# A change to a kernel

A Trainium2 kernel in raw Bass. Each change is traced through the code before it is run; then its result is given, and at the end why.

## The inputs

From the reference program:

~~~python
D_MODEL = 1024
BATCH = 1
SEQ = 512
DEPTH = 1
DEC_BATCH = 8
DEC_SEQ = 16
PAST_LEN = 256
CHUNK = 64
N_META = 16
META_CHUNK = -1
Q_BLOCK = 128
D_CONV = D_MODEL
CONV_W = 3
N_HEADS = 8
D_QK = 64
D_V = 2 * D_QK
D_ATTN = N_HEADS * D_V
PROJ_SIZES = (D_CONV, D_CONV, D_CONV, N_HEADS * 2 * D_QK, N_HEADS * 2 * D_QK, D_ATTN, D_MODEL, D_MODEL)
PROJ_SPLITS = (D_CONV, 2 * D_CONV, 3 * D_CONV, 3 * D_CONV + N_HEADS * 2 * D_QK, 3 * D_CONV + N_HEADS * 4 * D_QK, 3 * D_CONV + N_HEADS * 4 * D_QK + D_ATTN, 3 * D_CONV + N_HEADS * 4 * D_QK + D_ATTN + D_MODEL)
D_PROJ = 3 * D_CONV + N_HEADS * 4 * D_QK + D_ATTN + 2 * D_MODEL
N_GROUPS = 4
EXP_PER_GROUP = 8
N_EXPERTS = N_GROUPS * EXP_PER_GROUP
TOP_K_INNER = 2
D_EXPERT = D_MODEL // 4
ALPHA = (2.0 * DEPTH) ** 0.25
BETA = (8.0 * DEPTH) ** -0.25
LN_EPS = 1e-5
RMS_EPS = 1e-5
kernel_name = 'hybrid_conv_diffattn_hmoe_stream_step'
_drawn_inputs = setup_inputs
def setup_inputs(seed: int = 0) -> dict:
    key = jax.random.key(seed)
    ks = jax.random.split(key, 24)
    nrm = jax.random.normal
    f32 = jnp.float32
    return {
        'x_prompt': nrm(ks[0], (BATCH, SEQ, D_MODEL), f32),
        'x_sample': nrm(ks[1], (DEC_BATCH, DEC_SEQ, D_MODEL), f32),
        'cache_k': nrm(ks[2], (DEPTH, DEC_BATCH, N_META + PAST_LEN, N_HEADS, 2 * D_QK), f32),
        'cache_v': nrm(ks[3], (DEPTH, DEC_BATCH, N_META + PAST_LEN, N_HEADS, D_V), f32),
        'state_conv': nrm(ks[4], (DEPTH, DEC_BATCH, CONV_W - 1, D_CONV), f32),
        'meta_tokens': nrm(ks[5], (N_META, D_MODEL), f32),
        'w_in': nrm(ks[6], (DEPTH, D_MODEL, D_PROJ), f32) * D_MODEL ** -0.5,
        'conv_w': nrm(ks[7], (DEPTH, CONV_W, D_CONV), f32) * CONV_W ** -0.5,
        'lambda_qk': nrm(ks[8], (DEPTH, 4, D_QK), f32) * 0.1,
        'subln_g': 1.0 + 0.02 * nrm(ks[9], (DEPTH, D_V), f32),
        'w_branch': nrm(ks[10], (DEPTH, 2, D_CONV, D_MODEL), f32) * D_CONV ** -0.5,
        'w_out': nrm(ks[11], (DEPTH, D_MODEL, D_MODEL), f32) * (D_MODEL ** -0.5 * BETA),
        'ln1_g': 1.0 + 0.02 * nrm(ks[12], (DEPTH, D_MODEL), f32),
        'ln1_b': 0.02 * nrm(ks[13], (DEPTH, D_MODEL), f32),
        'w_group': nrm(ks[14], (DEPTH, D_MODEL, N_GROUPS), f32) * D_MODEL ** -0.5,
        'b_group': 0.01 * nrm(ks[15], (DEPTH, N_GROUPS), f32),
        'w_router': nrm(ks[16], (DEPTH, D_MODEL, N_EXPERTS), f32) * D_MODEL ** -0.5,
        'b_router': 0.01 * nrm(ks[17], (DEPTH, N_EXPERTS), f32),
        'w_gate_up': nrm(ks[18], (DEPTH, N_EXPERTS, D_MODEL, 2 * D_EXPERT), f32) * D_MODEL ** -0.5,
        'w_down': nrm(ks[19], (DEPTH, N_EXPERTS, D_EXPERT, D_MODEL), f32) * (D_EXPERT ** -0.5 * BETA),
        'ln2_g': 1.0 + 0.02 * nrm(ks[20], (DEPTH, D_MODEL), f32),
        'ln2_b': 0.02 * nrm(ks[21], (DEPTH, D_MODEL), f32),
    }
def setup_inputs(seed=0):
    import zlib
    import numpy as np
    out = dict(_drawn_inputs(seed))
    spreads = {}
    factors = {'subln_g': 6.148, 'b_group': 174.034, 'b_router': 8.0, 'ln2_g': 25.573, 'ln2_b': 23.831}
    for name, (base, spread) in spreads.items():
        noise = np.random.default_rng([zlib.crc32(name.encode()), seed]).standard_normal(out[name].shape)
        drawn = base * np.exp(spread * noise) if base else spread * noise
        out[name] = jnp.asarray(drawn.astype(out[name].dtype))
    for name, factor in factors.items():
        out[name] = (out[name] * factor).astype(out[name].dtype)
    return out
~~~

## The kernel

This version passes the check below. Parts that the changes do not touch are left out, as marked.

~~~python
from contextlib import ExitStack
import concourse.bass as bass
import numpy as np
from concourse import mybir
F32 = mybir.dt.float32
F32R = mybir.dt.float32r
U32 = mybir.dt.uint32
I32 = mybir.dt.int32
ALU = mybir.AluOpType
ACT = mybir.ActivationFunctionType
AX = mybir.AxisListType
P = 128
D = 1024
KT = D // P
META, SEQ, STREAMS, NEW, PAST = 16, 512, 8, 16, 256
SAMPLE = STREAMS * NEW
T = META + SEQ + SAMPLE
TOK = SEQ + SAMPLE
HALF = T // 2
TB = TOK // P
QB = SEQ // P
# ... lines 22 to 32 left out
SPARE = (2 * TOK) // (P + 1)
# ... lines 34 to 37 left out
UNITS = ["h", "cg", "bg", "gc", "ga", "k", "v", "q"]
NU = len(UNITS)
# ... lines 40 to 64 left out
def slab(nc, ctx, name, floats):
    base = (nc.sbuf_base + 31) // 32 * 32
    ctx.enter_context(nc.sbuf_tensor(name, [P, floats], F32))
    return lambda name, shape, dt, at: nc.alloc_sbuf_tensor_at(name, shape, dt, offset=base + 4 * at)
def project_and_attend(nc, d, keep):
    with ExitStack() as ctx:
        sb = lambda name, shape, dt=F32: ctx.enter_context(nc.sbuf_tensor(name, shape, dt))
        pb = lambda name, shape: ctx.enter_context(nc.psum_tensor(name, shape, F32))
        sem = lambda name: ctx.enter_context(nc.semaphore(name))
# ... lines 74 to 77 left out
        hi_place, lo_place = slab(nc, ctx, "hi_slab", 3 * 17 * P), slab(nc, ctx, "lo_slab", 3 * 9 * P + 2 * T + TOK)
        ya_hi, ya_lo = hi_place("ya_hi", [P, KT, TOK], F32R, 0), lo_place("ya_lo", [P, KT, TOK], F32R, 0)
        k_cache, v_cache = hi_place("k_cache", [P, 17, P], F32, 0), hi_place("v_cache", [P, 17, P], F32, 17 * P)
        kcT = hi_place("kcT", [P, 17 * P], F32, 34 * P)
        probT = lo_place("probT", [P, 2, 4 * P], F32, 0)
        at = 3 * 9 * P
        h_buf, u_buf, conv = (lo_place(*x) for x in (("h_buf", [P, T], F32, at), ("u_buf", [P, T], F32, at + T), ("conv", [P, TOK], F32, at + 2 * T)))
        u_hist = sb("u_hist", [P, STREAMS, NEW + 2])
        u_last = sb("u_last", [P, KT, 18])
        hist_T = sb("hist_T", [P, KT, 19])
        taps = hist_T[:, :, 16:19]
        gate = sb("gate", [P, 2, TOK])
        kT, vT, qT = sb("kT", [P, T]), sb("vT", [P, T]), sb("qT", [P, TOK])
        q_maps = sb("q_maps", [P, STREAMS, 32])
        k_rows, v_rows = sb("k_rows", [P, 6, P]), sb("v_rows", [P, 6, P])
        prob = sb("prob", [P, 2, META + SEQ])
        mix = sb("mix", [P, 2, META + SEQ])
        mixT, mixT_meta = keep["w_out_raw"][:].rearrange("p a b -> p (a b)").rearrange("p (t q) -> p t q", t=QB), sb("mixT_meta", [96, SEQ], F32R)
        v_meta, meta_mask = sb("v_meta", [96, P], F32R), sb("meta_mask", [P, 1])
        o_rows, row_scale = sb("o_rows", [P, 2, P]), sb("row_scale", [P, 2])
        neg_max, row_sum = sb("neg_max", [P, 2]), sb("row_sum", [P, 2])
        inv = sb("inv", [P, 4])
        lam = sb("lam", [P, 8])
        lam_in, lam_tmp = sb("lam_in", [P, 256]), sb("lam_tmp", [P, 64])
        x_rows = [buf[:, 8 * n:8 * n + 8, :].rearrange("p a b -> p (a b)") for buf in (k_cache, v_cache) for n in range(2)]
        x_rows.append(kcT[:, 0:D])
        meta_rows = kcT[0:META, D:2 * D]
# ... lines 105 to 111 stand in the diff
        meta_T = [bank_t[0:32, 384:512]] * (QB - 1) + [bank_s[0][0:32, 768:896]]
        bank_r = bank_s[1][:, 640:896]
        bank_n = bank_s[0][:, 640:768]
        ident = const[:, C_ID:C_ID + P]
        names = ["ident_in", "const_in", "meta_in", "state_in", "ones_ready", "lam_in_sem", "lam_sums", "lam_exp",
                 "turned", "turned_hi", "turned_lo", "meta_turned", "meta_hi", "meta_lo", "state_turned", "hist_done", "split_hi", "split_lo", "half_done", "hist_ready",
# ... lines 118 to 124 stand in the diff
        gate_stored = [sem("a_gate_stored0"), sem("a_gate_stored1")]
        gate_in = [sem("a_gate_in0"), sem("a_gate_in1")]
        evicted = [sem("a_evicted0"), sem("a_evicted1")]
        scores = [s["scores0"], s["scores1"]]
        max_ready = [s["max_ready0"], s["max_ready1"]]
        exp_done = [s["exp_done0"], s["exp_done1"]]
        block = ctx.enter_context(nc.Block())
        fill_t = lambda i, n: 10 * i - 8 + n
        fill_o = lambda i, n: 7 * i - 7 + n
        rows_t = lambda i, n: n if isinstance(i, int) and i == 0 else fill_t(i, T_ROWS + n)
        fill_s = lambda i, n: 5 * (i - 1) + n
        T_SAMPLE, T_PROMPT, T_ROWS = 3, 4, 8
        O_TURN, O_ROWS, O_SAMPLE, O_PROMPT, O_NORM = 2, 3, 4, 5, 6
        def turns(eng, body, second_branch):
            body(0, True, False)
            body(1, True, True)
            with eng.Fori(2, HEADS) as i:
                body(i, True, True)
            body(HEADS, False, True)
            second_branch(0, 0, False)
            second_branch(0, 1, False)
            with eng.Fori(1, KT // 2 - 1) as q:
                second_branch(q, 0, False)
                second_branch(q, 1, False)
            second_branch(KT // 2 - 1, 0, False)
            second_branch(KT // 2 - 1, 1, True)
        BRANCH = [NU * HEADS, NU * HEADS + KT]
        one = lambda t, x, cols=slice(0, TOK): t[:, bass.ds(x, 1), cols].rearrange("p a t -> p (a t)")
        def columns(u, half):
            first, w = (0, HALF) if UNITS[u] in ("h", "cg", "k", "v") else (META, TOK // 2)
# ... lines 155 to 158 left out
        def _(sp):
# ... lines 160 to 181 left out
            def body(i, units, attend):
                if not units:
# ... lines 184 to 186 left out
                for u, name in enumerate(UNITS):
                    n = NU * i + u
                    src = w_view[:, :, bass.ds(sp.snap(i * P + COL[name]) if not isinstance(i, int) else i * P + COL[name], P)]
                    wait(sp, s["split_lo"], n - 1)
                    if attend or u > 0:
                        sp.dma_start(w_raw[:, u % 2], src).then_inc(w_in_sem[u % 2], 16)
                    if u == 6:
                        for name, buf, done in (("cache_k", k_cache, "k_cache_in"), ("cache_v", v_cache, "v_cache_in")):
# ... lines 195 to 199 left out
                            else:
                                sp.wait_ge(s["o_full"], fill_o(i, O_ROWS) + 1)
# ... lines 202 to 205 left out
            sp.wait_ge(s["o_full"], fill_o(HEADS, O_PROMPT) + 1)
            for k in range(2):
                sp.dma_start(keep["w_out_raw"][:, k], d["w_out"][0, P * k:P * (k + 1), :]).then_inc(keep["w_out_in"][k], 16)
            sp.wait_ge(s["ya_lo_done"], KT)
# ... lines 210 to 217 left out
        def _(pe):
# ... lines 219 to 235 left out
            def warm(n):
                for _ in range(n):
                    pe.matmul(bank_o[:, 0:P], ones[:], ones[:], start=True, stop=True)
# ... lines 239 to 251 left out
            def unit(i, u, attend):
                n = NU * i + u
                pe.wait_ge(s["split_lo"], n + 1)
                first = u == 0 and not attend
                if u == 0 and attend:
                    pe.wait_ge(s["k_cache_in"], 48 * i)
                for half in range(2):
# ... lines 259 to 266 left out
                    for k in range(KT):
# ... lines 268 to 274 left out
                        if u == 0 and attend and (half, k) in CACHE_AT:
                            turn_cache(i, CACHE_AT[half, k])
            def branch_product(br, m, par):
                n = BRANCH[br] + m
                hi, lo, ready = ((x_hi, x_lo, s["yc_lo_done"]), (ya_hi, ya_lo, s["ya_lo_done"]))[br]
                pe.wait_ge(s["split_lo"], n + 1)
                def part(k, half):
                    cols = slice(TOK // 2 * half, TOK // 2 * (half + 1))
                    out = bank_u[half][:, 0:TOK // 2]
# ... lines 284 to 301 left out
            def turn_cache(i, f):
                if f % 2 == 0:
                    bank, full, free, n = bank_t, "t_full", "t_free", fill_t(i, f // 2)
                else:
                    bank, full, free, n = bank_o, "o_full", "o_free", fill_o(i, f // 2) + 1
# ... lines 307 to 310 left out
            def sample_scores(i):
                pe.wait_ge(s["q_maps_ready"], i)
                pe.wait_ge(s["t_free"], fill_t(i, 3))
                pe.wait_ge(s["o_free"], fill_o(i, 2) + 1)
                for g in range(2):
# ... lines 316 to 320 left out
                    pe.matmul(bank_s[g][:, 3 * P:4 * P], q_all, kT[:, META + SEQ:T], start=True, stop=True).then_inc(scores[g], 1)
            def sample_turn(i):
                pe.wait_ge(s["r_free"], 2 * i)
                for g, bank, full, free, n in ((0, bank_t, "t_full", "t_free", fill_t(i, T_SAMPLE)),
                                               (1, bank_o, "o_full", "o_free", fill_o(i, O_TURN) + 1)):
# ... lines 326 to 330 left out
            def sample_values(i):
                pe.wait_ge(s["v_cache_in"], 48 * i)
                pe.wait_ge(s["t_free"], fill_t(i, T_SAMPLE) + 1)
                pe.wait_ge(s["o_free"], fill_o(i, O_ROWS) + 1)
                for g in range(2):
                    cols = slice(P * g, P * (g + 1))
                    for t in range(OWN):
                        for j in range(4):
                            pe.matmul(bank_o[32 * j:32 * (j + 1), cols], probT[:, g, P * t + 32 * j:P * t + 32 * (j + 1)],
                                      v_cache[:, OWN * (4 * g + j) + t, :], start=(t == 0), stop=False)
                    pe.matmul(bank_o[:, cols], probT[:, g, 2 * P:3 * P], v_cache[:, 16, :], start=False, stop=False)
                    last = pe.matmul(bank_o[:, cols], probT[:, g, 3 * P:4 * P], v_rows[:, 4, :], start=False, stop=True)
                last.then_inc(s["o_full"], 1)
            def sample_merge(i):
                pe.wait_ge(s["o_free"], fill_o(i, O_SAMPLE) + 1)
                for g in range(2):
                    last = pe.matmul(bank_o[:, 0:P], o_rows[:, g, :], const[:, C_SPREAD + P * g:C_SPREAD + P * (g + 1)],
                                     start=(g == 0), stop=(g == 1))
                last.then_inc(s["o_full"], 1)
# ... lines 350 to 356 left out
                        last = pe.matmul(bank_s[m][:, 512:w], qT[r, P * b:P * (b + 1)], kT[r, 512:w], start=True, stop=True)
                    last.then_inc(scores[m], 1)
            def prompt_turn(i, b):
                pe.wait_ge(s["mix_ready"], 4 * (i - 1) + b + 1)
                pe.wait_ge(s["t_free"], fill_t(i, T_PROMPT + b))
                wait(pe, s["mix_meta_lo"], 4 * (i - 1) + b)
                for t in range(b + 1):
                    last = pe.transpose(bank_t[:, P * t:P * (t + 1)], mix[:, b % 2, META + P * t:META + P * (t + 1)], ident)
                pe.transpose(meta_T[b], mix[:, b % 2, 0:32], ident).then_inc(s["t_full"], 1)
            def prompt_values(i):
                pe.wait_ge(s["t_free"], fill_t(i, T_PROMPT + QB - 1) + 1)
                pe.wait_ge(s["mix_meta_copied"], 4 * i)
                pe.wait_ge(s["o_free"], fill_o(i, O_PROMPT) + 1)
                pe.wait_ge(s["v_meta_done"], i)
                pe.matmul(bank_o[:], v_meta[:], mixT_meta[:], start=True, stop=False)
                for t in range(QB):
                    last = pe.matmul(bank_o[:, P * t:SEQ], v_rows[:, t, :], mixT[:, t, P * t:SEQ], start=False, stop=(t == QB - 1))
                last.then_inc(s["o_full"], 1)
            def turn_rows(i, n):
                src, u = ((kT, 5), (vT, 6))[n]
                for half in range(2):
                    pe.wait_ge(evicted[half], NU * i + u + 1)
                wait(pe, s["t_free"], rows_t(i, n))
                for t in range(QB):
                    last = pe.transpose(bank_t[:, P * t:P * (t + 1)], src[:, META + P * t:META + P * (t + 1)], ident)
                last.then_inc(s["t_full"], 1)
# ... lines 383 to 392 stand in the diff
                    pe.wait_ge(evicted[half], NU * HEADS)
                    for k in range(4):
                        last = pe.transpose(bank_u[half][0:18, P * k:P * (k + 1)], u_last[:, 4 * half + k, :], ident)
                last.then_inc(s["last_turned"], 1)
            def body(i, units, attend):
                if not units:
                    turn_last()
                for u in range(NU):
                    if units:
                        unit(i, u, attend)
                    elif 1 <= u < 6:
                        branch_product(0, u, u % 2)
                    if attend:
                        if u == 0:
                            if not units:
                                pe.wait_ge(s["k_cache_in"], 48 * i)
                                for f in range(5):
                                    turn_cache(i, f)
                            sample_scores(i)
                            if not units:
                                pe.wait_ge(s["rows_copied"], 1)
                                branch_product(0, 0, 0)
                        if u == 1:
                            sample_turn(i)
                            prompt_scores(i, 0)
                        if u == 2:
                            sample_values(i)
                        if u == 3:
                            sample_merge(i)
                        if 2 <= u <= 5:
                            prompt_turn(i, u - 2)
                        if 2 <= u <= 4:
                            prompt_scores(i, u - 1)
# ... lines 426 to 432 stand in the diff
                        turn_rows(i, u - 6)
            turns(pe, body, lambda q, par, end: branch_product(1, 2 * q + par, par))
        @block.scalar
        def _(act):
            def split(i, u, pair=None):
                n = NU * i + u if pair is None else 2 * pair + u
                act.wait_ge(w_in_sem[u % 2], 16 * ((NU // 2) * i + u // 2 + 1 if pair is None else pair + 1))
                wait(act, s["half_done"], 2 * (n - 1))
                act.copy(w_hi[:, u % 2], w_raw[:, u % 2]).then_inc(s["split_hi"], 1)
            def take_tile(b):
                act.wait_ge(s["turned"], b + 1)
                act.copy(x_hi[:, :, META + P * b:META + P * (b + 1)], bank_s[b % 2][:].rearrange("p (k c) -> p k c", k=KT)).then_inc(s["turned_hi"], 1)
            def take_meta():
                act.wait_ge(s["meta_turned"], 1)
                act.copy(x_hi[:, :, 0:META], bank_t[:, 0:P].rearrange("p (k c) -> p k c", k=KT)).then_inc(s["meta_hi"], 1)
            for rows, src in ((slice(0, 16), d["state_conv"][0].rearrange("s j d -> (s j) d")), (slice(16, 19), d["conv_w"][0])):
                act.dma_start(state_rows[rows], src).then_inc(s["state_in"], 16)
            act.dma_start(state_rows[19:20, 0:P], d["subln_g"]).then_inc(s["state_in"], 16)
            take_tile(0)
            take_meta()
            take_tile(1)
            split(0, 0)
            take_tile(2)
            act.wait_ge(s["state_turned"], 1)
            act.copy(gain[:, 0:1], bank_u[1][:, 19:20])
            act.copy(hist_T[:], bank_u[1][:, 0:20 * KT].rearrange("p (k c) -> p k c", k=KT)[:, :, 0:19]).then_inc(s["hist_done"], 1)
            take_tile(3)
            take_tile(4)
            def evict_half(i, u, half):
                n = NU * i + u
# ... lines 463 to 467 left out
                if name == "h" and half == 0:
                    for x in range(2):
                        wait(act, evicted[x], NU * (i - 1) + 2)
# ... lines 471 to 485 left out
            def store_gate(i, u):
                name = UNITS[u]
                for half in range(2):
                    act.wait_ge(evicted[half], NU * i + u + 1)
                act.dma_start(d["gates"][int(name == "ga"), bass.ds(i, 1)].rearrange("a p t -> p (a t)"),
                              gate[:, int(name == "ga"), :]).then_inc(gate_stored[name == "ga"], 16)
            def take_cache_last(i, f):
                act.wait_ge(s["o_full"], fill_o(i, f // 2) + 1)
                act.copy(kcT[:, 4 * P * f:4 * P * (f + 1)], bank_o[:]).then_inc(s["o_free"], 1)
# ... lines 495 to 498 left out
            def take_probT(i):
                act.wait_ge(s["o_full"], fill_o(i, O_TURN) + 1)
                act.copy(probT[:, 1, :], bank_o[:]).then_inc(s["o_free"], 1)
# ... lines 502 to 513 left out
            def take_output(i, n, first, w):
                act.wait_ge(s["o_full"], fill_o(i, n) + 1)
                act.copy(ya[:, bass.ds(i - 1, 1), first:first + w].rearrange("p a t -> p (a t)"), bank_o[:, 0:w])
                act.activation(square[:, first:first + w], bank_o[:, 0:w], ACT.Square).then_inc(s["o_free"], 1)
            def take_rows(i, n):
# ... lines 519 to 531 left out
                act.dma_start(out[META:META + SEQ, :].rearrange("(b p) c -> p b c", p=P), rows[:, 0:QB, :]).then_inc(s["kv_stored"], 16)
                out = d["new_" + which + "_sample"][0, :, :, bass.ds(i, 1), :].rearrange("s q a c -> (s q) (a c)")
                act.dma_start(out, rows[:, 4, :]).then_inc(s["kv_stored"], 16)
            def take_roots(i):
                act.wait_ge(s["o_full"], fill_o(i, O_NORM) + 1)
                if not (isinstance(i, int) and i == 1):
                    act.wait_ge(s["normed"], i - 1)
                act.activation(root[:, SEQ:TOK], bank_n, ACT.Sqrt, bias=eps[:, 0:1], scale=1.0 / P)
                act.activation(root[:, 0:SEQ], bank_o[:], ACT.Sqrt, bias=eps[:, 0:1], scale=1.0 / P).then_inc(s["o_free"], 1)
            def store_last():
                act.wait_ge(s["last_turned"], 1)
                act.wait_ge(s["o_full"], fill_o(HEADS - 1, O_PROMPT) + 1)
# ... lines 544 to 550 left out
            def split_conv():
                act.wait_ge(s["half_done"], 2 * NU * HEADS)
                act.wait_ge(evicted[0], NU * HEADS)
                act.wait_ge(evicted[1], NU * HEADS)
                for k in range(KT):
                    act.copy(x_hi[:, k, 0:TOK], yc[:, k]).then_inc(s["yc_hi_done"], 1)
            def split_head(k):
                act.wait_ge(s["normed"], k + 1)
                act.copy(ya_hi[:, k], ya[:, k]).then_inc(s["ya_hi_done"], 1)
            def open_gate(br, m, par):
                act.wait_ge(gate_in[par], 16 * (KT // 2 * br + 1) + (16 * (m // 2) if isinstance(m, int) else 8 * (m - par)))
                act.activation(gate[:, par, :], gate[:, par, :], ACT.Sigmoid).then_inc(s["gate_ready"], 1)
            def body(i, units, attend):
                for u in range(NU):
                    if not units and u == 0:
                        take_cache_last(i, 1)
                    if u + 1 < NU:
# ... lines 568 to 570 left out
                    if units and UNITS[u] not in ("cg", "bg"):
                        for half in range(2):
                            if attend and u == 0:
# ... lines 574 to 578 left out
                    if units and not attend and u == 3:
                        act.wait_ge(s["lam_sums"], 1)
                        act.activation(lam[:, 2:4], lam[:, 0:2], ACT.Exp).then_inc(s["lam_exp"], 1)
                    if not units and u > 0:
                        open_gate(0, u, u % 2)
                    if attend:
                        if u == 0:
                            if not units:
# ... lines 587 to 592 left out
                        if 1 <= u <= 4:
                            if u == 1:
                                take_probT(i)
                            if u == 2 and not units:
                                act.wait_ge(s["last_stored"], 32)
                            if u == 3:
                                take_output(i, O_SAMPLE, SEQ, P)
# ... lines 600 to 604 left out
                        if u == 6:
                            take_output(i, O_PROMPT, 0, SEQ)
                        if u == 7:
                            take_roots(i)
                    if not units:
                        for k in {3: (0,), 4: (1,), 5: (2, 3), 6: (4, 5), 7: (6,)}.get(u, ()):
                            split_head(k)
                    if units and u >= 6:
                        take_rows(i, u - 6)
            def second_branch(q, par, end):
# ... lines 615 to 618 left out
                    split(0, 1 - par, BRANCH[1] // 2 + q + par)
                open_gate(1, m, par)
                if end:
                    for half in range(2):
                        cols = slice(TOK // 2 * half, TOK // 2 * (half + 1))
                        act.wait_ge(s["merged_done"], m + half + 1)
                        act.copy(one(x_hi, m, cols), one(yc, m, cols)).then_inc(s["merged_hi"], 1)
                    return
                act.wait_ge(s["merged_done"], m + 1)
                act.copy(one(x_hi, m), one(yc, m)).then_inc(s["merged_hi"], 1)
            turns(act, body, second_branch)
            act.wait_ge(s["kv_stored"], 96 * HEADS)
        @block.vector
        def _(v):
            def split(i, u, pair=None):
                n = NU * i + u if pair is None else 2 * pair + u
                v.wait_ge(s["split_hi"], n + 1)
                v.tensor_tensor(w_lo[:, u % 2], w_raw[:, u % 2], w_hi[:, u % 2].bitcast(F32), ALU.subtract).then_inc(s["split_lo"], 1)
            def take_tile(b):
                at = slice(META + P * b, META + P * (b + 1))
                v.wait_ge(s["turned_hi"], b + 1)
                v.tensor_tensor(x_lo[:, :, at], bank_s[b % 2][:].rearrange("p (k c) -> p k c", k=KT), x_hi[:, :, at].bitcast(F32),
                                ALU.subtract).then_inc(s["turned_lo"], 1)
            def take_meta():
                v.wait_ge(s["meta_hi"], 1)
                v.tensor_tensor(x_lo[:, :, 0:META], bank_t[:, 0:P].rearrange("p (k c) -> p k c", k=KT), x_hi[:, :, 0:META].bitcast(F32),
                                ALU.subtract).then_inc(s["meta_lo"], 1)
            v.memset(ones[:], 1.0).then_inc(s["ones_ready"], 1)
# ... lines 647 to 652 stand in the diff
            take_tile(1)
            split(0, 0)
            for b in range(2, TB):
                take_tile(b)
            def prepare():
                v.tensor_scalar(gain[:, 1:2], gain[:, 0:1], 1.0 - LAM_INIT, None, ALU.mult)
                v.wait_ge(s["lam_in_sem"], 16)
                for x in range(2):
                    v.tensor_tensor_reduce(lam_tmp[:], lam_in[:, 128 * x:128 * x + 64], lam_in[:, 128 * x + 64:128 * x + 128],
                                           1.0, 0.0, ALU.mult, ALU.add, lam[:, x:x + 1])
                    v.drain()
                v.sem_inc(s["lam_sums"], 1)
                v.wait_ge(s["lam_exp"], 1)
                v.scalar_tensor_tensor(lam[:, 4:5], lam[:, 3:4], -LAM_INIT, lam[:, 2:3], ALU.add, ALU.subtract)
                v.drain()
                v.wait_ge(s["const_in"], 16)
                v.tensor_scalar(lam[:, 6:7], lam[:, 4:5], -1.0, None, ALU.add)
                v.tensor_scalar(meta_mask[:], const[:, C_SIGN:C_SIGN + 1], -1.0, 1.0, ALU.mult, ALU.add)
                v.drain()
                v.tensor_scalar(lam[:, 5:6], lam[:, 6:7], const[:, C_SIGN:C_SIGN + 1], 1.0, ALU.mult, ALU.add)
            def evict_cg(i):
                n = NU * i + 1
                for half in range(2):
                    lo, hi = HALF * half, HALF * (half + 1)
                    v.wait_ge(evicted[half], n)
                    v.wait_ge(s["half_done"], 2 * n + half + 1)
                    v.tensor_tensor(u_buf[:, lo:hi], bank_u[half][:, 0:HALF], h_buf[:, lo:hi], ALU.mult).then_inc(evicted[half], 1)
                v.drain()
                v.tensor_copy(u_hist[:, :, 2:NEW + 2], u_buf[:, META + SEQ:T].rearrange("p (s q) -> p s q", q=NEW))
                v.tensor_copy(u_hist[:, :, 0:2], hist_T[:, bass.ds(i, 1), 0:16].rearrange("p a (s j) -> p (a s) j", j=2))
                v.tensor_copy(u_last[:, bass.ds(i, 1), 0:2].rearrange("p a c -> p (a c)"), u_buf[:, META + SEQ - 2:META + SEQ])
                v.drain()
                v.tensor_copy(u_last[:, bass.ds(i, 1), 2:18].rearrange("p a (s j) -> p (a s) j", j=2), u_hist[:, :, NEW:NEW + 2]).then_inc(s["hist_ready"], 1)
                for t in (2, 1, 0):
                    tap = taps[:, bass.ds(i, 1), t:t + 1].rearrange("p a b -> p (a b)")
                    to = conv[:, SEQ:TOK].rearrange("p (s q) -> p s q", q=NEW)
                    prompt, sample = u_buf[:, META - 2 + t:META - 2 + t + SEQ], u_hist[:, :, t:t + NEW]
                    if t == 2:
                        v.tensor_scalar(conv[:, 0:SEQ], prompt, tap, None, ALU.mult)
                        v.tensor_scalar(to, sample, tap, None, ALU.mult)
                    else:
                        v.scalar_tensor_tensor(conv[:, 0:SEQ], prompt, tap, conv[:, 0:SEQ], ALU.mult, ALU.add)
                        v.scalar_tensor_tensor(to, sample, tap, to, ALU.mult, ALU.add)
                    v.drain()
            def evict_bg(i):
                n = NU * i + 2
                for half in range(2):
                    w = TOK // 2
# ... lines 701 to 708 left out
            def take_cache(i):
                for f in (1, 3):
                    v.wait_ge(s["o_full"], fill_o(i, f // 2) + 1)
                    v.tensor_copy(kcT[:, 4 * P * f:4 * P * (f + 1)], bank_o[:]).then_inc(s["o_free"], 1)
# ... lines 713 to 734 left out
            def take_rows(i):
                v.wait_ge(s["o_full"], fill_o(i, O_ROWS) + 1)
                for g in range(2):
                    last = v.tensor_scalar(o_rows[:, g, :], bank_o[:, P * g:P * (g + 1)], row_scale[:, g:g + 1], None, ALU.mult)
                last.then_inc(s["o_free"], 1)
            def take_v_meta(i):
# ... lines 741 to 743 left out
                    v.tensor_scalar(v_meta[32 * x:32 * (x + 1), :], turned, meta_mask[0:32, :], None, ALU.mult)
                v.drain()
                v.scalar_tensor_tensor(v_meta[64:96, :], turned, meta_mask[0:32, :], v_meta[0:32, :].bitcast(F32),
                                       ALU.mult, ALU.subtract).then_inc(s["v_meta_done"], 1)
            def take_turned(i, b):
                v.wait_ge(s["t_free"], fill_t(i, T_PROMPT + b) + 1)
                cols = slice(P * b, P * (b + 1))
                v.tensor_tensor(mixT_meta[32:64, cols], meta_T[b], mixT_meta[0:32, cols].bitcast(F32),
                                ALU.subtract).then_inc(s["mix_meta_lo"], 1)
                v.tensor_copy(mixT_meta[64:96, cols], mixT_meta[0:32, cols].bitcast(F32)).then_inc(s["mix_meta_copied"], 1)
            def combine_maps(i, b):
                w = keys(b)
                v.wait_ge(exp_done[0], fill_s(i, 1 + b) + 1)
                v.wait_ge(exp_done[1], fill_s(i, 1 + b) + 1)
                v.reciprocal(inv[:, 0:2], row_sum[:])
                v.drain()
                v.tensor_scalar(mix[:, b % 2, 0:w], prob[:, 0, 0:w], inv[:, 0:1], None, ALU.mult)
                v.tensor_scalar(inv[:, 2:3], inv[:, 1:2], lam[:, 4:5], None, ALU.mult)
                v.drain()
                v.scalar_tensor_tensor(mix[:, b % 2, 0:w], prob[:, 1, 0:w], inv[:, 2:3], mix[:, b % 2, 0:w], ALU.mult, ALU.add).then_inc(s["mix_ready"], 1)
            def norm(i):
                v.wait_ge(s["o_free"], fill_o(i, O_NORM) + 2)
                v.reciprocal(root[:], root[:])
                v.drain()
                y = ya[:, bass.ds(i - 1, 1), :].rearrange("p a t -> p (a t)")
                v.scalar_tensor_tensor(y, y, gain[:, 1:2], root[:], ALU.mult, ALU.mult).then_inc(s["normed"], 1)
            def split_conv():
# ... lines 771 to 776 stand in the diff
            def evict_branch(br, m, par):
                n = BRANCH[br] + m
                v.wait_ge(s["gate_ready"], KT * br + m + 1)
                for half in range(2):
                    cols = slice(TOK // 2 * half, TOK // 2 * (half + 1))
                    v.wait_ge(s["half_done"], 2 * n + half + 1)
                    to = one(yc, m, cols) if br == 0 else gated[:, cols]
                    v.tensor_tensor(to, bank_u[half][:, 0:TOK // 2], gate[:, par, cols], ALU.mult).then_inc(evicted[half], 1)
            def norm_and_evict(i):
                n = BRANCH[0] + NU - 1
                v.wait_ge(s["o_free"], fill_o(i, O_NORM) + 2)
                for half in range(2):
                    cols = slice(TOK // 2 * half, TOK // 2 * (half + 1))
                    v.reciprocal(root[:, cols], root[:, cols])
                    v.wait_ge(s["gate_ready"], NU)
                    v.wait_ge(s["half_done"], 2 * n + half + 1)
                    v.tensor_tensor(one(yc, NU - 1, cols), bank_u[half][:, 0:TOK // 2], gate[:, (NU - 1) % 2, cols], ALU.mult).then_inc(evicted[half], 1)
                y = ya[:, HEADS - 1, :]
                v.drain()
                v.scalar_tensor_tensor(y, y, gain[:, 1:2], root[:], ALU.mult, ALU.mult).then_inc(s["normed"], 1)
            def lay_out_q(i):
                for half in range(2):
                    v.wait_ge(evicted[half], NU * i + 8)
                for m in range(2):
                    r = slice(64 * m, 64 * m + 64)
                    q = qT[r, SEQ:TOK].rearrange("p (s q) -> p s q", q=NEW)
                    last = v.tensor_copy(q_maps[r, :, NEW * m:NEW * (m + 1)], q)
                last.then_inc(s["q_maps_ready"], 1)
            def body(i, units, attend):
                for u in range(NU):
                    if not units and u == 0:
                        take_cache_last(i)
                    if u + 1 < NU:
                        split(i, u + 1)
                    else:
                        split(i + 1, 0)
                    if units and UNITS[u] == "cg":
                        if not attend:
                            v.wait_ge(s["hist_done"], 1)
                        evict_cg(i)
                    if units and not attend and u == 3:
# ... lines 818 to 823 stand in the diff
                        evict_branch(0, u, u % 2)
                    if attend:
                        if u == 0:
                            if units:
                                take_cache(i)
                            else:
                                split_conv()
                            maximum(i, 0, 4 * P)
                            if not units:
                                evict_branch(0, 0, 0)
                            scale_rows(i)
                            take_v_meta(i - 1)
                        if u == 1:
                            take_probT(i)
                        if u == 2:
                            take_rows(i)
                        if 2 <= u <= 5:
                            take_turned(i, u - 2)
                        if 1 <= u <= 4:
                            maximum(i, u, keys(u - 1))
                            combine_maps(i, u - 1)
                    if not units:
                        for k in {3: (0,), 4: (1,), 5: (2, 3), 6: (4, 5), 7: (6,)}.get(u, ()):
                            split_head(k)
                    if attend and u == 5 and not (isinstance(i, int) and i == 1):
                        norm(i - 1)
                if units:
                    lay_out_q(i)
            def second_branch(q, par, end):
# ... lines 853 to 857 left out
                if end:
                    v.wait_ge(s["gate_ready"], 2 * KT)
                    for half in range(2):
                        cols = slice(TOK // 2 * half, TOK // 2 * (half + 1))
                        v.wait_ge(s["half_done"], 2 * (BRANCH[1] + m) + half + 1)
                        v.tensor_tensor(gated[:, cols], bank_u[half][:, 0:TOK // 2], gate[:, par, cols], ALU.mult).then_inc(evicted[half], 1)
                        v.drain()
                        v.tensor_tensor(one(yc, m, cols), gated[:, cols], one(yc, m, cols), ALU.add).then_inc(s["merged_done"], 1)
                        v.wait_ge(s["merged_hi"], m + half + 1)
                        v.tensor_tensor(one(x_lo, m, cols), one(yc, m, cols), one(x_hi, m, cols).bitcast(F32), ALU.subtract)
# ... lines 868 to 870 left out
                v.tensor_tensor(one(yc, m), gated, one(yc, m), ALU.add).then_inc(s["merged_done"], 1)
                v.wait_ge(s["merged_hi"], m + 1)
                v.tensor_tensor(one(x_lo, m), one(yc, m), one(x_hi, m).bitcast(F32), ALU.subtract)
            turns(v, body, second_branch)
def route(nc, d, keep):
    with ExitStack() as ctx:
        sb = lambda name, shape, dt=F32: ctx.enter_context(nc.sbuf_tensor(name, shape, dt))
# ... lines 878 to 890 left out
        stats, mv, scratch, eps = sb("stats", [P, 12]), sb("mv", [P, 2]), sb("scratch1", [P, 4]), sb("eps1", [P, 1])
# ... lines 892 to 896 left out
        ones = sb("ones1", [P, P])
# ... lines 898 to 917 left out
        def sync(sp):
# ... lines 919 to 942 left out
            sp.dma_start(d["h_rows"][P * (TB - 1):TOK, :], h[:, TB - 1, :]).then_inc(h_stored[(TB - 1) % 2], 16)
# ... lines 944 to 946 left out
        def tensor(pe):
# ... lines 948 to 980 left out
            def prefix(b):
# ... lines 982 to 985 left out
                pe.matmul(out, ones[:], both[:, b:b + 1, :].to_broadcast((P, TB - b, EXPERTS)),
# ... lines 987 to 1023 left out
        def scalar(act):
# ... lines 1025 to 1031 left out
            for b in range(TB):
# ... lines 1033 to 1038 left out
                act.activation(scratch[:, 0:1], mv[:, 1:2], ACT.Sqrt, bias=eps[:, 0:1], scale=1.0).then_inc(root_done, 1)
# ... lines 1040 to 1057 left out
        def gpsimd(g):
# ... lines 1059 to 1073 left out
            for j in range(2):
                g.indirect_dma_start(out=keep["rows"][:, j, :], out_offset=None, in_=d["h_rows"],
                                     in_offset=bass.IndirectOffsetOnAxis(ap=token[:, j:j + 1], axis=0),
                                     bounds_check=TOK - 1, oob_is_err=False).then_inc(rows_in[j], 16)
        def vector(v):
            for k in range(KT):
                v.wait_ge(split_hi, k + 1)
                v.tensor_tensor(w_lo[:, k], w_raw[k], w_hi[:, k].bitcast(F32), ALU.subtract).then_inc(split_lo, 1)
            v.memset(ones[:], 1.0)
# ... lines 1083 to 1086 left out
            v.memset(eps[:], EPS).then_inc(consts_done, 1)
            v.wait_ge(small_in, SMALL)
            halves = [slice(512 * x, 512 * (x + 1)) for x in range(2)]
            def norm(b):
# ... lines 1091 to 1102 left out
                for cols in halves:
                    v.scalar_tensor_tensor(p[:, cols], p[:, cols], mv[:, 0:1], ln_g[:, cols], ALU.subtract, ALU.mult)
# ... lines 1105 to 1109 left out
            def pick(b):
# ... lines 1111 to 1117 left out
                v.tensor_tensor(shifted[:, b, 0:GROUPS], group8[:, 0:GROUPS], top8[:, 0:1].to_broadcast((P, GROUPS)), ALU.subtract)
# ... lines 1119 to 1128 left out
                v.tensor_tensor(shifted[:, b, 4:5], top8[:, 1:2], top8[:, 0:1], ALU.subtract).then_inc(shifted_ready, 1)
# ... lines 1130 to 1183 left out
            for x in range(3):
                t = slice(2 * x, 2 * x + 2)
                v.wait_ge(keep["up_hi_done"], x + 1)
                v.tensor_tensor(up_lo[:, t, :], keep["up_raw"][0][:, t, :], up_hi[:, t, :].bitcast(F32), ALU.subtract).then_inc(keep["up_lo_done"], 1)
        return {"sync": sync, "tensor": tensor, "scalar": scalar, "gpsimd": gpsimd, "vector": vector}
def run_experts(nc, d, keep):
    with ExitStack() as ctx:
        sb = lambda name, shape, dt=F32: ctx.enter_context(nc.sbuf_tensor(name, shape, dt))
# ... lines 1192 to 1264 left out
        def gpsimd(g):
            def gather(j):
                wait(g, x_turned, 2 * (j - 1))
                g.indirect_dma_start(out=rows[:, j % 2, :], out_offset=None, in_=d["h_rows"],
                                     in_offset=bass.IndirectOffsetOnAxis(ap=token[:, j:j + 1], axis=0),
                                     bounds_check=TOK - 1, oob_is_err=False).then_inc(rows_in[j % 2], 16)
            def scatter(j):
                g.wait_ge(y_taken, j + 1)
                g.indirect_dma_start(out=d["y_choice"], out_offset=bass.IndirectOffsetOnAxis(ap=choice[:, j:j + 1], axis=0),
                                     in_=y_rows[:, j % 2, :], in_offset=None,
                                     bounds_check=2 * TOK - 1, oob_is_err=False).then_inc(y_stored[j % 2], 16)
# ... lines 1276 to 1395 left out
        def vector(v):
            def split_up(j, par, parts=range(4)):
                for x in parts:
                    v.wait_ge(up_hi_done, 4 * j + x + 1)
                    s = slice(2 * x, 2 * x + 2)
                    v.tensor_tensor(up_lo[:, s, :], up_raw[par][:, s, :], up_hi[:, s, :].bitcast(F32), ALU.subtract).then_inc(up_lo_done, 1)
            def take_rows(j, par):
                for half in range(2):
                    v.wait_ge(x_hi_done, 2 * j + half + 1)
                    s = slice(4 * half, 4 * half + 4)
                    v.tensor_tensor(xT_lo[:, par, s, :], bank_x[half][:].rearrange("p (k c) -> p k c", k=4), xT_hi[:, par, s, :].bitcast(F32),
                                    ALU.subtract).then_inc(x_lo_done, 1)
            def body(j, n, par, first, left):
                for x in range(2):
                    v.wait_ge(down_hi_done, 2 * j + x + 1)
                    v.tensor_tensor(down_lo[:, par, x, :], down_raw[par][:, x, :], down_hi[:, par, x, :].bitcast(F32), ALU.subtract).then_inc(down_lo_done, 1)
# ... lines 1412 to 1421 left out
                v.tensor_tensor(aT_lo[:], bank_a[:, 0:2 * P].rearrange("p (k c) -> p k c", k=2), aT_hi[:].bitcast(F32), ALU.subtract).then_inc(a_lo_done, 1)
# ... lines 1423 to 1430 left out
            def lay_out_spare():
# ... lines 1432 to 1442 left out
                v.tensor_tensor(starts, ends, extra, ALU.subtract)
# ... lines 1444 to 1486 left out
def combine(nc, d, keep):
    with ExitStack() as ctx:
        sb = lambda name, shape, dt=F32: ctx.enter_context(nc.sbuf_tensor(name, shape, dt))
# ... lines 1490 to 1493 left out
        stats, mv, scratch, eps = keep["stats2"], keep["mv2"], keep["scratch2"], keep["eps2"]
# ... lines 1495 to 1501 left out
        def sync(sp):
            for b in range(TB):
                for n in range(2):
                    sp.dma_start(picked[:, b, n, :], d["y_choice"][TOK * n + P * b:TOK * n + P * (b + 1), :]).then_inc(picked_in[b][n], 16)
# ... lines 1506 to 1526 left out
        def scalar(act):
            for b in range(TB):
                act.wait_ge(var_ready, b + 1)
                act.activation(scratch[:, b, 0:1], mv[:, b, 1:2], ACT.Sqrt, bias=eps, scale=1.0).then_inc(root_done, 1)
# ... lines 1531 to 1540 left out
        def vector(v):
# ... lines 1542 to 1548 left out
            def center(b):
                y = picked[:, b, 0, :]
                if b < LAST:
                    v.scalar_tensor_tensor(y, bank_y[b % 4], mv[:, b, 0:1], ln_g, ALU.subtract, ALU.mult).then_inc(taken, 1)
                else:
                    for cols in halves:
                        v.scalar_tensor_tensor(y[:, cols], bank_y[b % 4][:, cols], mv[:, b, 0:1], ln_g[:, cols], ALU.subtract, ALU.mult)
# ... lines 1556 to 1568 left out
def program(nc, d):
    with ExitStack() as ctx:
        sb = lambda name, shape, dt=F32: ctx.enter_context(nc.sbuf_tensor(name, shape, dt))
        x_place = slab(nc, ctx, "x_slab", 2 * KT * T)
        x_hi, x_lo = x_place("x_hi", [P, KT, T], F32R, 0), x_place("x_lo", [P, KT, T], F32R, KT * T)
        keep = {"x_hi": x_hi, "x_lo": x_lo, "const": sb("const_sb", [P, C_COLUMN]), "yc": sb("yc", [P, KT, TOK]), "ya": sb("ya", [P, KT, TOK]),
# ... lines 1575 to 1577 left out
        d["gates"] = nc.dram_tensor("gates", [2, KT, P, TOK], F32).ap()
        d["h_rows"] = nc.dram_tensor("h_rows", [TOK, D], F32).ap()
        d["y_choice"] = nc.dram_tensor("y_choice", [2 * TOK, D], F32).ap()
        sem = lambda name: ctx.enter_context(nc.semaphore(name))
# ... lines 1582 to 1588 left out
        keep.update(ln2_g=free[:, 0:D], ln2_b=free[:, D:2 * D], ln2_in=sem("ln2_in"))
        late = free[:, 3 * D:5 * D]
        small = sb("small2", [P, TB * 18 + 1])
        keep.update(diag=late[:, 0:2 * TB * P].rearrange("p (b n c) -> p b n c", b=TB, n=2), diag_alpha=late[:, 2 * TB * P:2 * TB * P + P],
                    diag_ready=sem("diag_ready"), spare_counted=sem("spare_counted"), sem=sem,
                    stats2=small[:, 0:12 * TB].rearrange("p (b x) -> p b x", b=TB), mv2=small[:, 12 * TB:14 * TB].rearrange("p (b x) -> p b x", b=TB),
                    scratch2=small[:, 14 * TB:18 * TB].rearrange("p (b x) -> p b x", b=TB), eps2=small[:, 18 * TB:18 * TB + 1])
        project_and_attend(nc, d, keep)
        banks = ctx.enter_context(nc.psum_tensor("banks", [P, 8 * 512], F32))
        keep["ps"] = lambda x, n=1: banks[:, 512 * x:512 * (x + n)]
        keep["rows_in"] = [sem("rows_in0"), sem("rows_in1")]
        with nc.sbuf_tensor("hot", [P, 2, TB, EXPERTS], F32) as hot, nc.sbuf_tensor("over", [P, TB + 1, EXPERTS], F32) as over, \
                nc.sbuf_tensor("column", [P, P], F32) as column, \
                nc.sbuf_tensor("first_up", [P, KT, 512], F32) as up, nc.sbuf_tensor("first_down", [P, 2, D], F32) as down, \
                nc.sbuf_tensor("w_hi_space", [P, KT * D], F32R) as w_hi, nc.sbuf_tensor("w_lo_space", [P, KT * D], F32R) as w_lo:
# ... lines 1604 to 1612 left out
        block = ctx.enter_context(nc.Block())
# ... lines 1614 to 1635 left out
OUTPUTS = {
    "y_prompt": (1, SEQ, D), "y_sample": (STREAMS, NEW, D),
    "new_k_prompt": (1, 1, META + SEQ, HEADS, P), "new_v_prompt": (1, 1, META + SEQ, HEADS, P), "new_conv_prompt": (1, 1, 2, D),
# ... lines 1639 to 1652 left out
~~~

## The check

Each version is built for the chip and then run in the instruction-level simulator with its race detector on. The run must end, and the outputs must be finite and agree with the reference within bounds. A version can fail by a data race, a semaphore race, a deadlock, NaN or inf, wrong values, a read of memory that it has not written, or a refusal by the build. The simulator fills memory that was never written with NaN and refuses most reads of bytes that still belong to an earlier tile.

## Change 1, to the kernel above

~~~diff
--- before.py
+++ after.py
@@ -105,7 +105,10 @@
         state_rows = mixT[0:20, 0:2, :].rearrange("p a b -> p (a b)")
         last_rows = mixT[0:18, 0:2, :].rearrange("p a b -> p (a b)")
         gated = kT[:, 0:TOK]
-        square, root, ones, eps, gain = sb("square", [P, TOK]), sb("root", [P, TOK]), sb("ones", [P, P]), sb("eps", [P, 1]), sb("gain", [P, 2])
+        square_place = slab(nc, ctx, "square_slab", TOK)
+        square, square_lo = square_place("square", [P, TOK], F32, 0), square_place("square_lo", [P, SEQ], F32R, 0)
+        square_hi, ones_r = sb("square_hi", [P, SEQ], F32R), sb("ones_r", [P, P], F32R)
+        root, ones, eps, gain = sb("root", [P, TOK]), sb("ones", [P, P]), sb("eps", [P, 1]), sb("gain", [P, 2])
         bank_u = [pb("bank_u0", [P, 512]), pb("bank_u1", [P, 512])]
         bank_s = [pb("bank_s0", [P, 1024]), pb("bank_s1", [P, 1024])]
         bank_t, bank_o = pb("bank_t", [P, 512]), pb("bank_o", [P, 512])
@@ -118,7 +121,7 @@
                  "k_cache_in", "v_cache_in", "t_full", "t_free", "o_full", "o_free", "r_full", "r_free",
                  "max_ready0", "max_ready1", "exp_done0", "exp_done1", "scores0", "scores1", "mix_ready",
                  "q_maps_ready", "kv_stored", "last_stored", "last_turned", "rows_copied",
-                 "yc_hi_done", "yc_lo_done", "ya_hi_done", "ya_lo_done", "normed", "gate_ready", "merged_done", "merged_hi", "mix_meta_lo", "mix_meta_copied", "v_meta_done"]
+                 "yc_hi_done", "yc_lo_done", "ya_hi_done", "ya_lo_done", "normed", "gate_ready", "merged_done", "merged_hi", "mix_meta_lo", "mix_meta_copied", "v_meta_done", "square_split"]
         s = {n: sem("a_" + n) for n in names}
         x_in = [sem(f"a_x_in{b}") for b in range(TB)]
         w_in_sem = [sem("a_w_in0"), sem("a_w_in1")]
@@ -383,10 +386,15 @@
                 wait(pe, s["r_free"], 2 * i + n)
                 pe.transpose(bank_r[:, 0:P], src[:, META + SEQ:T], ident)
                 pe.transpose(bank_r[0:32, P:2 * P], src[:, 0:32], ident).then_inc(s["r_full"], 1)
-            def sum_squares(i):
+            def sum_squares(i, units):
                 pe.wait_ge(s["o_free"], fill_o(i, O_NORM) + 1)
                 pe.matmul(bank_n, ones[:], square[:, SEQ:TOK], start=True, stop=True)
-                pe.matmul(bank_o[:], ones[:], square[:, 0:SEQ], start=True, stop=True).then_inc(s["o_full"], 1)
+                if units:
+                    pe.wait_ge(s["square_split"], i)
+                    pe.matmul(bank_o[:], ones_r[:], square_hi[:], start=True, stop=False)
+                    pe.matmul(bank_o[:], ones_r[:], square_lo[:], start=False, stop=True).then_inc(s["o_full"], 1)
+                else:
+                    pe.matmul(bank_o[:], ones[:], square[:, 0:SEQ], start=True, stop=True).then_inc(s["o_full"], 1)
             def turn_last():
                 pe.wait_ge(s["hist_ready"], KT)
                 for half in range(2):
@@ -426,7 +434,7 @@
                         if u == 6:
                             prompt_values(i)
                         if u == 7:
-                            sum_squares(i)
+                            sum_squares(i, units)
                     if not units and u >= 6:
                         branch_product(0, u, u % 2)
                     if units and u >= 6:
@@ -647,6 +655,8 @@
             v.memset(eps[:], EPS)
             v.memset(q_maps[:], 0.0)
             v.drain()
+            v.tensor_copy(ones_r[:], ones[:])
+            v.drain()
             v.sem_inc(s["o_free"], 1)
             take_tile(0)
             take_meta()
@@ -771,6 +781,11 @@
                 for k in range(KT):
                     v.wait_ge(s["yc_hi_done"], k + 1)
                     v.tensor_tensor(x_lo[:, k, 0:TOK], yc[:, k], x_hi[:, k, 0:TOK].bitcast(F32), ALU.subtract).then_inc(s["yc_lo_done"], 1)
+            def split_square(i):
+                v.wait_ge(s["o_free"], fill_o(i, O_PROMPT) + 2)
+                v.tensor_copy(square_hi[:], square[:, 0:SEQ])
+                v.drain()
+                v.tensor_tensor(square_lo[:], square[:, 0:SEQ], square_hi[:].bitcast(F32), ALU.subtract).then_inc(s["square_split"], 1)
             def split_head(k):
                 v.wait_ge(s["ya_hi_done"], k + 1)
                 v.tensor_tensor(ya_lo[:, k], ya[:, k], ya_hi[:, k].bitcast(F32), ALU.subtract).then_inc(s["ya_lo_done"], 1)
@@ -818,6 +833,8 @@
                         prepare()
                     if units and UNITS[u] == "bg":
                         evict_bg(i)
+                    if units and attend and u == NU - 1:
+                        split_square(i)
                     if not units and u == NU - 1:
                         norm_and_evict(i)
                     elif not units and u > 0:
~~~

### Trace

**Step 1. The diff, hunk by hunk.**
- Hunk 1: `square` moves from its own tensor into a slab of TOK = 640 floats. `square_lo` [P,512] F32R is placed at the same offset 0. `square_hi` [P,512] F32R and `ones_r` [P,128] F32R are new.
- Hunk 2: semaphore `square_split`.
- Hunk 3: `sum_squares(i, units)`. With units, the bank_o product becomes two F32R matmuls behind a wait on `square_split`; without, it stays as it was.
- Hunk 4: the call passes `units`.
- Hunk 5: VectorE copies `ones` to `ones_r`, then drains, before the first `o_free` increment.
- Hunk 6: `split_square(i)` waits on `o_free`, writes `square_hi`, drains, then writes `square_lo` and increments.
- Hunk 7: the call at u = 7 when units and attend.

**Step 2. The slab and the overlay.** `slab` rounds `nc.sbuf_base` up to 32 and then reserves the slab. Could `square` sit past the reserved bytes and run into `square_hi`? Only if the allocator itself did not round starts to 32. `hi_slab` and `lo_slab` use the same helper, but the lines before them are left out, so they do not settle it. The formula mirrors a 32-byte allocator. A small risk stays. Bytes: `square` covers 0..2559 of the slab and `square_lo` covers 0..2047, so `square[:, SEQ:TOK]` (2048..2559) is outside the overlay.

**Step 3. Space.** Growth is 2048 + 512 = 2560 bytes per partition. Printed tensors live in this phase: x_slab 41984, yc and ya 40960, hi_slab 26112, lo_slab 21632, w_out_raw seen through `mixT` as 2048 floats = 8192, and the run from `u_hist` to `gain` about 41 KB. That is near 180 KB. The weight buffers by their use are three of [P,2,8,128], 24576 bytes, giving about 204.6 KB (decimal) before `const` and `small2`. The Trainium skill's SBUF page gives about 208 KiB usable, 212992 bytes. `const` has width C_COLUMN, which is left out, so the total cannot be formed. Nothing printed shows an overflow, but this is a real uncertainty. The semaphore count grows by one; the full count is left out.

**Step 4. `ones_r`.** `v.memset(ones[:], 1.0)` is followed by a `v.drain()`, then the copy, another drain, and `v.sem_inc(s["o_free"], 1)`. The first reader is `sum_squares(1)`, which waits for `o_free` ≥ fill_o(1,6)+1 = 7. The drain before the increment makes `ones_r` complete by then. 1.0 is exact after any rounding.

**Step 5. Counts on `o_free`.** fill_o(i,n) = 7i−7+n. The initial increment gives 1, and each taken fill adds one. At i = 1, fills 0..5 taken give 7. `split_square(1)` waits for fill_o(1,5)+2 = 7, the take of O_PROMPT. At i = 4 it waits for 28, at i = 7 for 49; PE waits for fill_o(i,6)+1, the same numbers. Can 7i be reached before the Square of O_PROMPT? PE issues a fill only after the preceding one is freed, so increments are serial, and number 7i is the one on `act.activation(square[:, first:first + w], ...)`. ScalarE's write is complete at that point.

**Step 6. `square_split` counts.** Calls happen for i = 1 and for Fori 2..7, one increment each. PE waits for i, so values 1, 2, ..., 7 match. i = 0 has attend False on both sides. At i = 8, `units` is False: no split, no wait, and PE reads F32 `square[:, 0:SEQ]`, which ScalarE has freshly written. Both sides agree.

**Step 7. Inside `split_square`.** Does the second instruction see `square_hi`? The VectorE page warns that program order alone leaves a same-engine read stale; the explicit `v.drain()` stands between them. `square_lo` is written over the bytes of `square[:, 0:SEQ]` that the same instruction reads, element onto the same element at the same width. A `tensor_tensor` has no two-port mode, so no half runs ahead. The copy's read of `square` is finished by the drain too.

**Step 8. PE against VectorE.** While VectorE writes slab bytes 0..2047, PE may run `pe.matmul(bank_n, ones[:], square[:, SEQ:TOK], ...)`, reading 2048..2559. Disjoint. The later F32R products wait for `square_split`, whose increment sits on the `square_lo` write; `square_hi` finished before the drain.

**Step 9. Reuse in the next head.** Could ScalarE's O_SAMPLE Square of head i+1, or O_PROMPT, overwrite bytes PE still reads? `take_roots(i)` waits for `o_full` ≥ fill_o(i,6)+1, incremented by the second F32R matmul. Matmuls complete in program order by the TensorE page, so bank_n's and the hi product's reads are done as well. Later Squares follow on ScalarE. `square_hi` of head i+1 is rewritten after `o_free` 7(i+1), which lies after that take. Ordered.

**Step 10. Deadlock at u = 7.** PE runs `unit(i,7)`, then waits for `square_split`. VectorE first does `split(i+1, 0)`, needing `split_hi` from ScalarE. ScalarE's `split(i+1,0)` needs half_done 2(8i+7), i.e. through `unit(i,6)`, already done, and the weight load for the next unit, gated by an earlier `split_lo`. ScalarE's eviction of unit 7 needs `unit(i,7)`. `take_roots(i)` also needs `normed` i−1, raised at VectorE u = 5. VectorE then reaches `split_square`, whose `o_free` value came from ScalarE at u = 6. `lay_out_q` stands after it and needs unit 7's evictions, done before `take_roots`. Is there a cycle? None of these waits depends on the sum of squares.

**Step 11. Operands and PSUM.** Both operands of each new product are F32R in SBUF, 128 columns stationary and 512 moving, output 512 fp32 in one bank. `start=True, stop=False` then `start=False, stop=True`, with no PE write between, so the bits cleared and set by the first are the ones the second adds on. Every F32R operand is written under an F32R name by VectorE, which suits a builder that asks for rounded producers. The reads back use `.bitcast(F32)`.

**Step 12. Values.** hi is the rounded square and lo the rounded rest, so their sum keeps nearly full fp32 accuracy; the weights are exactly 1. The eps and 1/P handling is unchanged.

**Step 13. Weighing.** No ordering, count or legality fault appears. The riskiest new access is `square_lo` over live `square` bytes; `v.wait_ge(s["o_free"], fill_o(i, O_PROMPT) + 2)` closes it on one side and the `o_full` wait in `take_roots` on the other. What remains is SBUF space, which cannot be summed from the printed lines. The forecast is a pass, with a build refusal for space as the main alternative.

Verdict before the run: it passes the check (chance of passing: 82 in 100).

### Result

The version passed the check. It also gave the right result on a Trainium2 chip.

## Why change 1 passed

A near version failed with a data race:

~~~text
RaceCondition: Single-core race (core 0)
READ(ones) without proper synchronization with prior op WRITE(ones) which is DVE instruction #1, but this READ is only synchronized with DVE instructions through #0.
Prior Instruction I-3742 : DVE Memset out=[dt.float32@ones_set:[[128, 128], [1, 128]]] mode=Const constant=1065353216  update:S[a_ones_ready]++1
Current Instruction I-3745 : DVE TensorCopy out=[dt.float32r@ones_r_set:[[128, 128], [1, 128]]] in=[dt.float32@ones_set:[[128, 128], [1, 128]]] 
~~~

From that version to this one:

~~~diff
--- before.py
+++ after.py
@@ -655,4 +655,5 @@
             v.memset(eps[:], EPS)
             v.memset(q_maps[:], 0.0)
+            v.drain()
             v.tensor_copy(ones_r[:], ones[:])
             v.drain()
~~~

The copy `v.tensor_copy(ones_r[:], ones[:])` reads bytes that `v.memset(ones[:], 1.0)` wrote earlier on the same engine. The near version failed at this read. The `v.drain()` after `v.memset(q_maps[:], 0.0)` orders the two.

The near version lacks exactly that line. Its message names the Memset I-3742 writing `ones` and the TensorCopy I-3745 reading it, "only synchronized with DVE instructions through #0". The memset's `ones_ready` increment does not help, because VectorE does not wait on it before the copy.

The rule comes from the message and from the VectorE page: program order alone does not make a same-engine read-after-write safe. That page also measured that one intervening VectorE op removes the stale read. Here `v.memset(eps[:], EPS)` and `v.memset(q_maps[:], 0.0)` intervene, so harm on the chip without the drain is not run and doubtful. The checker still requires the order.

The overlay of `square_lo` on `square` holds too. `split_square` waits for `fill_o(i, O_PROMPT) + 2` = 7i, the increment on ScalarE's last Square, and a drain separates `square_hi` from its reader. PE waits for `square_split` ≥ i. The next Squares follow `take_roots`, which waits for `o_full` ≥ 7i.

The trace in hindsight. Step 4 decided it: it placed the drain between the memset of `ones` and the copy. Steps 5 to 9 recount correctly, with `o_free` waits of 7, 28 and 49 for i = 1, 4 and 7. Step 3 is false at "about 41 KB": from `u_hist` to `gain` the printed shapes sum to 43448 bytes with the new tensors, 40888 without the 2560 added. Its total becomes 206904 bytes before `const` and `small2`. Steps 2 and 3 rested on an allocator and a `C_COLUMN` not printed, and step 10 on left-out eviction lines and the left-out `wait` helper. The result settles the space, slab and deadlock doubts for this build.

To carry over. When a change makes a raw Bass VectorE stream read a constant it earlier wrote only for another engine, check that a drain or a semaphore wait that covers the write stands between the write and the new read; an increment alone does not count.
